# A change to a kernel

A Trainium2 kernel in raw Bass. Each change is traced through the code before it is run; then its result is given, and at the end why.

## The inputs

From the reference program:

~~~python
D_MODEL = 1024
BATCH = 1
SEQ = 256
DEPTH = 2
CTX_LEN = 256
GRID_W = 64
N_EVEN = (DEPTH + 1) // 2
N_ODD = DEPTH // 2
EPS = 1e-6
LRU_WIDTH = D_MODEL
LRU_BLOCKS = 16
LRU_BLOCK = LRU_WIDTH // LRU_BLOCKS
LRU_C = 8.0
CONV_WIDTH = 4
CONV_LEFT = 2
DN_HEADS = 8
DN_DK = 128
DN_DV = 128
DN_CHUNK = 64
DN_QKV = DN_HEADS * (2 * DN_DK + DN_DV)
GATE_COL_SCALE = 0.1
EVEN_SPLITS = [LRU_WIDTH, 2 * LRU_WIDTH, 2 * LRU_WIDTH + DN_QKV, 2 * LRU_WIDTH + DN_QKV + DN_HEADS * DN_DV,
               2 * LRU_WIDTH + DN_QKV + DN_HEADS * DN_DV + 2 * DN_HEADS]
EVEN_IN_COLS = 2 * LRU_WIDTH + DN_QKV + DN_HEADS * DN_DV + 4 * DN_HEADS
EVEN_MIX = LRU_WIDTH + DN_HEADS * DN_DV
N_Q_HEADS = 8
N_KV_HEADS = 4
Q_PER_KV = N_Q_HEADS // N_KV_HEADS
HEAD_DIM = 128
ROPE_AXIS_DIM = HEAD_DIM // 2
ROPE_THETA = 10000.0
Q_BLOCK = 128
ATT_COLS = (N_Q_HEADS + 2 * N_KV_HEADS) * HEAD_DIM
D_FF = 4 * D_MODEL
kernel_name = 'hybrid_rglru_gdn_gqa_prefix_dit'
F32 = jnp.float32
~~~

The reference program's inputs, by name, type and shape:

~~~text
x: float32 [1, 256, 1024]
c: float32 [1, 1024]
ctx: float32 [1, 256, 1024]
c_ctx: float32 [1024]
norm_mix_g: float32 [2, 1024]
norm_mlp_g: float32 [2, 1024]
w_mod: float32 [2, 1024, 6144]
b_mod: float32 [2, 6144]
mlp_w1: float32 [2, 1024, 4096]
mlp_w2: float32 [2, 4096, 1024]
even_w_in: float32 [1, 1024, 6176]
lru_conv_w: float32 [1, 4, 1024]
lru_conv_b: float32 [1, 1024]
lru_w_a: float32 [1, 2, 16, 64, 64]
lru_b_a: float32 [1, 2, 1024]
lru_w_i: float32 [1, 2, 16, 64, 64]
lru_b_i: float32 [1, 2, 1024]
lru_lambda: float32 [1, 2, 1024]
dn_conv_w: float32 [1, 4, 3072]
dn_a_log: float32 [1, 2, 8]
dn_dt_bias: float32 [1, 2, 8]
dn_norm_g: float32 [1, 128]
even_w_out: float32 [1, 2048, 1024]
attn_w_qkv: float32 [1, 1024, 2048]
attn_q_norm_g: float32 [1, 128]
attn_k_norm_g: float32 [1, 128]
attn_w_o: float32 [1, 1024, 1024]
final_norm_g: float32 [1024]
~~~

## The kernel

This version passes the check below. Parts that the changes do not touch are left out, as marked.

~~~python
from contextlib import ExitStack
import numpy as np
import concourse.bass as bass
from concourse import mybir
F32 = mybir.dt.float32
F32R = mybir.dt.float32r
ACT = mybir.ActivationFunctionType
ALU = mybir.AluOpType
ENG = mybir.EngineType
P = 128
D = 1024
KT = D // P
T = 512
# ... lines 14 to 20 left out
UNIT_K, UNIT_C = 4, 256
RAW, SPLIT = 4, 2
MOD_BATCH, MOD_ALL = 8, 48
PRIME_SPLIT, PRIME_EVAC, PRIME_SLOT, PRIME_MOD, PRIME_HID = 4, 4, 2, 4, 4
CONST_AT = {}
def make_consts():
    i = np.arange(P)
    row, col = i[:, None], i[None, :]
    parts = [("ident", row == col), ("ones", np.ones((P, P))), ("le", row <= col), ("ge", row >= col),
# ... lines 30 to 65 left out
def segments():
    segs = [("xr", "w_in", 0, 8, 0, 2), ("qkv", "w_in", 2048, 8, 0, 6), ("z", "w_in", 5120, 8, 0, 2),
            ("yr", "w_in", 1024, 8, 0, 2), ("out", "w_out", 0, 16, 0, 2)]
# ... lines 69 to 76 left out
SEG = {}
ORDER = []
def plan():
    unit = pair = up = 0
    for name, w, c0, kt, kr, bodies in segments():
        s = dict(name=name, w=w, c0=c0, kt=kt, kr=kr, bodies=bodies, unit=unit, pair=pair, upp=kt // UNIT_K, up=up)
        SEG[name] = s
# ... lines 84 to 89 left out
def build(nc, a, out):
    ctx = ExitStack()
    with ctx:
# ... lines 93 to 107 left out
        xT = place("xT", [KT, T])
# ... lines 109 to 123 left out
        sp_p = place("sp_p", [sp_n])
        gate_bias = place("gate_bias", [2, 16])
        lru_c = sp_x[:, 64:80]
        mod_off = base[0]
        base[0] += 16384
        free = base[0]
        KB = 1024
        def F(name, kb, shape, dt=F32):
            return at(name, free + int(kb * KB), shape, dt)
        qkv = F("qkv", 0, [24, T])
        xc = F("xc", 48, [8, T])
        siluz = F("siluz", 64, [8, T])
        gy = F("gy", 80, [8, T])
        h_hi = F("h_hi", 96, [KT, T], F32R)
        h_lo = F("h_lo", 112, [KT, T], F32R)
        assert free + 128 * KB <= nc.sbuf_usable_end
        xin = F("xin", 32, [NT, D])
        rowsA = F("rowsA", 48, [P])
        rowsB = F("rowsB", 48.5, [P])
        rowsC = F("rowsC", 49, [P])
        wg = F("wg", 64, [8, 32])
# ... lines 145 to 150 stand in the diff
        relu = F("relu", 64, [4, T])
        hid_hi = F("hid_hi", 0, [16, T], F32R)
        hid_lo = F("hid_lo", 32, [16, T], F32R)
        mix_hi = F("mix_hi", 0, [16, T], F32R)
        mix_lo = F("mix_lo", 80, [16, T], F32R)
        d_n = F("d_n", 80, [2, 4, P])
        d_t = F("d_t", 84, [2, 4, P])
        d_tt = F("d_tt", 88, [2, 4, P])
        d_at = F("d_at", 92, [2, 4, P])
        d_gu = F("d_gu", 96, [2, 4, P])
        d_vd = F("d_vd", 96, [2, 4, P])
        d_dt = F("d_dt", 100, [2, 4, P])
        d_vn = F("d_vn", 100, [2, 4, P])
        d_eg = F("d_eg", 104, [2, 4, P])
        d_qd = F("d_qd", 108, [2, 4, P])
        d_s = F("d_s", 112, [2, 4, P])
        d_r = F("d_r", 116, [2, 4, P])
        d_pc = F("d_pc", 120, [2, 4, P // 2])
        sq2 = F("sq2", 112, [2, T])
        rt2 = F("rt2", 116, [2, T])
        rs2 = F("rs2", 120, [2, T])
# ... lines 172 to 184 left out
        y_out = F("y_out", 0, [KT, T - CTX])
# ... lines 186 to 191 left out
        bank = [ctx.enter_context(nc.psum_tensor(f"bank{i}", [P, 512], F32)) for i in range(8)]
        MODB, X0, X1, X2 = 4, 5, 6, 7
        def C(name):
            lo_, hi_ = CONST_AT[name]
            return cst[:, lo_:hi_]
# ... lines 197 to 228 left out
        s_gate = sem("s_gate")
        s_gps = sem("s_gps")
# ... lines 231 to 238 left out
        l2 = {x: sem(f"l2_{x}") for x in ("sq", "ss", "rs", "out")}
        dnn = {x: sem(f"dnn_{x}") for x in ("sq", "ss", "rs", "out")}
        qkn = {x: sem(f"qkn_{x}") for x in ("sq", "ss", "rs", "out")}
        s_mix_hi = sem("s_mix_hi")
        s_mix_lo = sem("s_mix_lo")
# ... lines 244 to 266 left out
        for n in ("mix0", "mlp0", "mix1", "mlp1", "fin"):
            norm_sems[n] = {x: sem(f"{n}_{x}") for x in ("sq", "ss", "rt", "t", "hi", "lo")}
# ... lines 269 to 274 left out
        BA, BB, BC = (0, 2), (1, 3), (X0, X1)
# ... lines 276 to 293 left out
        def _(sp):
# ... lines 295 to 331 left out
            for s in ORDER:
                if s["name"] == "z":
                    sp.wait_ge(s_lzero, 1)
                    for d in range(2):
                        for g, name in enumerate(("lru_w_a", "lru_w_i")):
# ... lines 337 to 369 left out
        def _(act):
            def split_hi(u, j):
                act.wait_ge(raw_in[j % RAW], u_count(u, j))
                act.wait_ge(slot_free, u + 1)
                act.activation(w_hi[:, j % SPLIT], raw[:, j % RAW], ACT.Copy).then_inc(hi_ready, 1)
            def u_count(u, j):
                return (u - (j % RAW)) * (16 // RAW) + 16
            def mod_copy(b):
# ... lines 378 to 380 left out
                act.activation(mod_row[:, :], bank[mod_bank(b)][:, :], ACT.Copy).then_inc(mod_rows, 1)
# ... lines 382 to 394 left out
            def segment(s, last=False):
                per_body = 2 * s["upp"]
                name = s["name"]
                def evac(it, pair):
# ... lines 399 to 401 left out
                    for t in range(2):
                        tl = it * 4 + (2 * pair + t)
                        ps = tile_ps(pair, t)
                        if name == "xr":
                            act.activation(dyn(xc, tl), ps, ACT.Identity, bias=dynv("conv_b", tl),
                                           scale=dynv("conv_w", tl + 16)).then_inc(tap, 1)
                        if name == "qkv":
                            act.activation(dyn(qkv, tl), ps, ACT.Copy, scale=dynv("dn_conv", tl + 48)).then_inc(tap, 1)
                        if name == "z":
                            act.activation(dyn(siluz, tl), ps, ACT.Silu).then_inc(act_evac, 1)
                        if name == "yr":
# ... lines 413 to 417 left out
                        if name == "q":
                            act.activation(dyn(q1, tl), tile_ps(pair, t, T - CTX), ACT.Copy).then_inc(act_evac, 1)
                        if name in "kv" and len(name) == 1:
                            act.activation(dyn(k1 if name == "k" else v1, tl), ps, ACT.Copy).then_inc(act_evac, 1)
                def after(it, pair):
                    if name == "qkv":
                        for t in range(2):
                            wait_alone(evac_done, it * 4 + (2 * s["pair"] + 2 * pair + t + 1 + PRIME_EVAC))
                            d_ = dyn(qkv, it * 4 + (2 * pair + t))
                            act.activation(d_, d_, ACT.Silu).then_inc(s_silu, 1)
                    if name.startswith("up"):
                        n0 = 0 if "0" == name[2] else CTX
                        for t in range(2):
                            wait_alone(s_sq, it * 4 + (s["up"] + 2 * pair + t + 1))
                            act.activation(bass_tok(hid_hi, it * 4 + (2 * pair + t), n0), relu[:, 2 * pair + t, n0:T],
                                           ACT.Copy).then_inc(s_hid, 1)
                def body(it, ahead):
# ... lines 435 to 438 left out
                    if name.startswith("up"):
                        after(it, 0)
# ... lines 441 to 443 left out
                    if name == "qkv":
                        after(it, 0)
                    evac(it, 1)
                    after(it, 1)
# ... lines 448 to 454 left out
            def norm(sems_, layer, which, c0, before=None):
                n = T - c0
                segs = [x for x in SEGS if x[1] >= c0]
                for k in range(KT):
                    if before:
                        act.wait_ge(evac_done, 2 * SEG[before]["pair"] + k + 1 + PRIME_EVAC)
                    act.activation(n_sq[:, k, 0:n], xT[:, k, c0:T], ACT.Square).then_inc(sems_["sq"], 1)
                act.preload_act_table_set("natural_log_exp_and_others")
                act.wait_ge(sems_["ss"], KT)
                alink(act.activation(n_rt[:, 0:n], bank[X0][:, 0:n], ACT.Ln, scale=1.0 / D, bias=C("eps")))
                act.activation(n_rs[:, 0:n], n_rt[:, 0:n], ACT.Exp, scale=-0.5).then_inc(sems_["rt"], 1)
                if which is None:
                    return
                if before is None:
                    mod_copy(0)
                    split_hi(0, 0)
                    split_hi(1, 1)
                for k in range(KT):
                    act.wait_ge(sems_["t"], k + 1)
                    for v, t0, t1 in segs:
                        sh = modv[:, layer, 3 * which, k, v:v + 1]
                        act.activation(h_hi[:, k, t0:t1], n_t[:, k % 4, t0 - c0:t1 - c0], ACT.Identity, bias=sh)\
                           .then_inc(sems_["hi"], 1)
            act.wait_ge(s_vec, 1)
            act.activation(cs[:, :, 0:2].rearrange("p k v -> p v k"), V("c_ctx", 0, 16).rearrange("p (v k) -> p v k", v=2),
                           ACT.Silu).then_inc(s_cs, 1)
            for k in range(0, KT, 2):
                act.wait_ge(s_xps, k + 1)
                act.activation(xT[:, k], bank[X1][:, :], ACT.Copy).then_inc(s_xa, 1)
            act.wait_ge(s_xa, 4)
            act.wait_ge(s_xd, 4)
            norm(norm_sems["mix0"], 0, 0, 0)
# ... lines 487 to 504 stand in the diff
                act.wait_ge(s_lps, t_ + 1)
                if t_ >= 2:
                    act.wait_ge(l_out, t_ - 1)
                for d in range(2):
                    for g, (buf, bn) in enumerate(((l_a, "b_a"), (l_i, "b_i"))):
                        act.activation(buf[:, 2 * (t_ % 2) + d], bank[2 * d + g][:, :], ACT.Sigmoid,
                                       bias=V(bn, 8 * d + t_)).then_inc(l_sig, 1)
            gates(0)
            for t_ in range(8):
                act.wait_ge(l_sig, 4 * (t_ + 1))
                for d in range(2):
                    j, cc = 2 * (t_ % 2) + d, lru_c[:, 8 * d + t_:8 * d + t_ + 1]
                    act.activation(l_t[:, j], l_a[:, j], ACT.Tanh, scale=cc).then_inc(link_a, 1)
                for d in range(2):
                    acount[0] += 1
                    j, cc = 2 * (t_ % 2) + d, lru_c[:, 8 * d + t_:8 * d + t_ + 1]
                    act.wait_ge(link_a, acount[0])
                    act.activation(l_a[:, j], l_a[:, j], ACT.Exp, scale=cc).then_inc(l_exp, 1)
                if t_ == 6:
                    mod_copy(1)
                if t_ < 7:
                    gates(t_ + 1)
# ... lines 527 to 533 stand in the diff
                        if i >= 2:
                            act.wait_ge(sems_["ss"], i - 1)
                        x_, n = tiles[i]
                        act.activation(sq2[:, i % 2, 0:n], x_, ACT.Square).then_inc(sems_["sq"], 1)
                    if i >= 1:
                        j = i - 1
                        n = tiles[j][1]
                        act.wait_ge(sems_["ss"], j + 1)
                        if j >= 2:
# ... lines 543 to 548 stand in the diff
            mod_copy(2)
            rstd(l2, [(qkv[:, t_], T) for t_ in range(16)], 1.0)
            mod_copy(3)
            def flat(ap):
                return ap.rearrange("p a c -> p (a c)")
            def tokens(i):
                act.wait_ge(p_tok, i + 1)
                act.activation(flat((v_tok, k_tok)[i % 4 // 2][:, i % 2]), bank[X2][:, :], ACT.Copy).then_inc(a_tok, 1)
            def decays(q):
                g = q % 2
                act.wait_ge(p_dt, q + 1)
                if q >= 2:
                    act.wait_ge(v_s, q - 1)
                act.activation(flat(d_dt[:, g]), bank[BA[g]][:, :], ACT.Exp)
                act.activation(flat(d_eg[:, g]), bank[BB[g]][:, :], ACT.Exp).then_inc(a_dt, 1)
            def pairs(q):
                act.wait_ge(p_x1, q + 1)
                act.activation(flat(d_t[:, q % 2]), bank[BB[q % 2]][:, :], ACT.Copy).then_inc(a_t1, 1)
            tokens(0)
            tokens(1)
            decays(0)
            pairs(0)
            for q in range(HALVES + 1):
                this, tail, prep = q < HALVES, q >= 1, q + 1 < HALVES
                if q == MOD_TURN:
                    mod_copy(4)
                for l in range(len(LEVELS)):
                    if this and l in (2, 4) and q % 4 == 0:
                        tokens(q + 1 + l // 2)
                    if prep and l in (2, 4) and q % 4 == 3:
                        tokens(q + l // 2)
                    if this:
                        act.wait_ge(p_x, lev(q, l))
                        act.activation(flat(d_tt[:, q % 2]), bank[BB[q % 2]][:, :], ACT.Copy).then_inc(a_tt, 1)
                    if l == 1 and tail:
                        g, h0, st, n = half(q - 1)
                        if st % 2 == 0:
                            act.wait_ge(p_o, q)
                            act.activation(qkv[:, 16 + h0:20 + h0, n * P:(n + 1) * P],
                                           bank[BB[g]][:, :].rearrange("p (a c) -> p a c", a=4), ACT.Copy).then_inc(a_o, 1)
                    if l == 2 and prep:
                        decays(q + 1)
                    if l == 4 and prep:
                        pairs(q + 1)
# ... lines 593 to 604 stand in the diff
                norm(norm_sems[nm], layer, 1, 0 if layer == 0 else CTX, ("out", "wo")[layer])
                for half in (0, 1):
                    segment(SEG[f"up{layer}{half}"])
                    segment(SEG[f"down{layer}{half}"], last and half == 1)
            mlp(0, False)
            norm(norm_sems["mix1"], 1, 0, 0, "down01")
            for nm in ("q", "k", "v"):
                segment(SEG[nm])
            act.wait_ge(act_evac, 32)
            rstd(qkn, [(q1[:, h], T - CTX) for h in range(8)] + [(k1[:, h], T) for h in range(4)], 1.0 / P)
            for h in range(4):
                act.wait_ge(p_v1, h + 1)
                act.activation(v1_tok[:, h].rearrange("p a c -> p (a c)"), bank[(X2, 3)[h % 2]][:, :], ACT.Copy).then_inc(a_v1, 1)
            def heads_out(h):
                act.wait_ge(p_pv, 2 * h + 2)
                act.activation(att_hi[:, h, CTX:T], bank[(X0, X1)[h % 2]][:, 0:T - CTX], ACT.Copy).then_inc(a_ah, 1)
            for i in range(17):
                if i < 16:
                    act.wait_ge(v_mx, i + 1)
                    if i >= 2:
                        act.wait_ge(p_pt, i - 1)
                    act.activation(prob[:, i % 2], bank[i % 2][:, :], ACT.Exp, scale=float(P) ** -0.5,
                                   bias=smx[:, 1, i:i + 1], accum_out=smx[:, 2, i:i + 1]).then_inc(a_ex, 1)
                if i >= 1:
# ... lines 629 to 632 left out
                    act.activation(probT[:, j % 2].rearrange("p a c -> p (a c)"), bank[2 + j % 2][:, :], ACT.Copy).then_inc(a_pt, 1)
# ... lines 634 to 636 left out
            segment(SEG["wo"])
            mlp(1, True)
            norm(norm_sems["fin"], 1, None, CTX, "down11")
            for i in range(4):
                act.wait_ge(p_y, i + 1)
                act.activation(o_tok[:, i // 2, (i % 2) * 512:(i % 2) * 512 + 512], bank[i][:, :], ACT.Copy).then_inc(a_y, 1)
        @block.vector
        def _(dve):
# ... lines 645 to 651 left out
            def split_lo(u, j):
                dve.wait_ge(hi_ready, u + 1)
                dve.tensor_tensor(w_lo[:, j % SPLIT], raw[:, j % RAW], w_hi[:, j % SPLIT].bitcast(F32),
                                  ALU.subtract).then_inc(split_done, 1)
# ... lines 656 to 659 left out
            def segment(s, last=False):
                per_body = 2 * s["upp"]
                name = s["name"]
                def evac(it, pair):
                    ps_done = it * per_body + (s["unit"] + (pair + 1) * s["upp"] + PRIME_SLOT)
                    if name in ("xr", "qkv"):
                        buf, cn, nt_, base_, cb = (xc, "conv_w", 8, 0, 0) if name == "xr" else (qkv, "dn_conv", 24, 8, 24)
                        cb = 2 * s["pair"]
                        for n, (j, o0, i0, w_) in enumerate(((1, 1, 0, 255), (0, 2, 0, 254), (3, 0, 1, 255))):
# ... lines 669 to 681 left out
                    elif name in ("z", "yr", "q", "k", "v"):
# ... lines 683 to 685 left out
                    elif name.startswith("up"):
# ... lines 687 to 692 left out
                        for t in range(2):
                            dve.wait_ge(s_hid, it * 4 + (s["up"] + 2 * pair + t + 1))
                            tl = it * 4 + (2 * pair + t)
                            dve.tensor_tensor(dyn(hid_lo, tl, n0), relu[:, 2 * pair + t, n0:T],
                                              dyn(hid_hi, tl, n0).bitcast(F32), ALU.subtract).then_inc(hid_done, 1)
# ... lines 698 to 726 left out
            def act_base(name):
                return {"z": SEG["z"]["pair"], "yr": SEG["z"]["pair"]}.get(name, SEG["q"]["pair"] - 8)
# ... lines 729 to 741 left out
            def norm(sems_, layer, which, c0):
                n = T - c0
                segs = [x for x in SEGS if x[1] >= c0]
                dve.wait_ge(sems_["rt"], 1)
                if which is None:
                    return
                def scaled(k):
                    if k >= 4:
                        dve.wait_ge(sems_["lo"], k - 3)
                    for i, (v, t0, t1) in enumerate(segs):
# ... lines 752 to 754 left out
                    ins.then_inc(sems_["t"], 1)
                def low(k):
                    dve.wait_ge(sems_["hi"], len(segs) * (k + 1))
                    for v, t0, t1 in segs:
                        ins = dve.scalar_tensor_tensor(out=h_lo[:, k, t0:t1], in0=n_t[:, k % 4, t0 - c0:t1 - c0],
                                                       scalar=modv[:, layer, 3 * which, k, v:v + 1],
                                                       in1=h_hi[:, k, t0:t1].bitcast(F32), op0=ALU.add, op1=ALU.subtract)
                    ins.then_inc(sems_["lo"], 1)
                scaled(0)
                scaled(1)
                for k in range(KT):
                    if k + 2 < KT:
                        scaled(k + 2)
                    low(k)
            dve.wait_ge(s_rows, 1)
            dve.tensor_copy(vec[:, 0:P], bank[X0][:, 0:P])
            dve.tensor_copy(vec[:, VEC_B:VEC_B + VEC_B_ROWS], bank[X0][:, P:P + VEC_B_ROWS])
            dve.tensor_copy(vec[:, VEC_C:VEC_C + 96], bank[X0][:, 2 * P:2 * P + 96]).then_inc(s_vec, 1)
            for k in range(1, KT, 2):
                dve.wait_ge(s_xps, k + 1)
                dve.tensor_copy(xT[:, k], bank[X2][:, :]).then_inc(s_xd, 1)
            dve.wait_ge(s_vec, 1)
            evac_mod(0)
            make_gain(0, 0)
            split_lo(0, 0)
            split_lo(1, 1)
            norm(norm_sems["mix0"], 0, 0, 0)
            dve.wait_ge(s_gate, 1)
# ... lines 783 to 796 stand in the diff
            link(dve.tensor_tensor(sp_b[:, :], sp_a[:, :], sp_a[:, :], ALU.mult))
            link(dve.tensor_scalar(sp_p[:, :], sp_b[:, :], 1.0 / 17, None, ALU.mult))
            for n in range(15, 1, -2):
                link(dve.scalar_tensor_tensor(out=sp_p[:, :], in0=sp_p[:, :], scalar=1.0 / n, in1=sp_b[:, :], op0=ALU.add,
                                              op1=ALU.mult))
            link(dve.scalar_tensor_tensor(out=sp_p[:, :], in0=sp_p[:, :], scalar=1.0, in1=sp_a[:, :], op0=ALU.add, op1=ALU.mult))
            link(dve.tensor_scalar(sp_x[:, :], sp_x[:, :], 0.0, None, ALU.max))
            link(dve.scalar_tensor_tensor(out=sp_x[:, :], in0=sp_p[:, :], scalar=2.0, in1=sp_x[:, :], op0=ALU.mult, op1=ALU.add))
            link(dve.scalar_tensor_tensor(out=g_log[:, :, :], in0=sp_x[:, 0:64].rearrange("p (n c) -> p n c", c=16), scalar=-1.0,
                                          in1=gate_bias[:, 1, :].unsqueeze(1).to_broadcast([P, NT, 16]), op0=ALU.mult,
                                          op1=ALU.mult))
            dve.tensor_scalar(lru_c, lru_c, -LRU_C, None, ALU.mult).then_inc(s_gate, 1)
            segment(SEG["yr"])
            for t_ in range(8):
                if t_ == 7:
                    evac_mod(1)
                j = 2 * (t_ % 2)
                both = slice(j, j + 2)
                dve.wait_ge(l_exp, 2 * (t_ + 1))
                link(dve.tensor_tensor(l_q[:, both], l_a[:, both], l_a[:, both], ALU.mult))
                dve.scalar_tensor_tensor(out=l_t[:, both], in0=l_q[:, both], scalar=1.0, in1=l_t[:, both], op0=ALU.add,
                                         op1=ALU.mult).then_inc(l_w, 1)
                link(dve.tensor_tensor(l_i[:, both], l_i[:, both], xc[:, t_].unsqueeze(1).to_broadcast([P, 2, T]), ALU.mult))
                dve.wait_ge(l_sqrt, t_ + 1)
                link(dve.tensor_tensor(l_i[:, both], l_i[:, both], l_t[:, both], ALU.mult))
                dve.tensor_tensor_scan(l_q[:, j], l_a[:, j], l_i[:, j], 0.0, ALU.mult, ALU.add)
                j += 1
                link(dve.tensor_tensor_scan(l_q[:, j, CTX - 1::-1], l_a[:, j, CTX - 1::-1], l_i[:, j, CTX - 1::-1],
                                            0.0, ALU.mult, ALU.add))
                link(dve.tensor_tensor_scan(l_q[:, j, T - 1:CTX - 1:-1], l_a[:, j, T - 1:CTX - 1:-1],
# ... lines 827 to 833 stand in the diff
                dve.wait_ge(l2["rs"], t_ + 1)
                dve.scalar_tensor_tensor(out=qkv[:, t_], in0=qkv[:, t_], scalar=float(P) ** -0.5 if t_ < 8 else 1.0,
                                         in1=rs2[:, t_ % 2], op0=ALU.mult, op1=ALU.mult).then_inc(l2["out"], 1)
            evac_mod(3)
            def cols(buf, q):
                g, h0, st, n = half(q)
                return buf[:, n, 8 * g + h0:8 * g + h0 + 4].unsqueeze(2).to_broadcast([P, 4, P])
            def mask(name, w_=P):
                return C(name).unsqueeze(1).to_broadcast([P, 4, w_])
            def ps4(b_, c0_=0, w_=P):
                return bank[b_][:, c0_:c0_ + 4 * w_].rearrange("p (a c) -> p a c", a=4)
            def log_gates(q):
                g, h0, st, n = half(q)
                if st == 0:
                    link(dve.memset(d_s[:, g], 0.0))
                if q >= 2:
                    dve.wait_ge(p_s, q - 1)
                dve.tensor_tensor(d_gu[:, g], mask(("le", "ge")[g]), cols(g_log, q), ALU.mult).then_inc(v_gu, 1)
            def system(q):
                g, h0, st, n = half(q)
                dve.wait_ge(a_dt, q + 1)
# ... lines 855 to 860 left out
            def pairs(q):
# ... lines 862 to 864 left out
                dve.tensor_tensor(d_tt[:, g], mask("ident"), d_r[:, g], ALU.subtract).then_inc(v_tt, 1)
# ... lines 866 to 868 left out
            def decayed_q(q):
                g, h0, st, n = half(q)
                dve.tensor_tensor(d_qd[:, g], qkv[:, h0:h0 + 4, n * P:(n + 1) * P], d_eg[:, g], ALU.mult)
# ... lines 872 to 890 left out
            def add_output(q):
# ... lines 892 to 894 left out
                y_ = qkv[:, 16 + h0:20 + h0, n * P:(n + 1) * P]
# ... lines 896 to 914 left out
            for q in range(HALVES + 1):
                this, tail, prep = q < HALVES, q >= 1, q + 1 < HALVES
                g = q % 2
                for l, s_ in enumerate(LEVELS):
# ... lines 919 to 932 left out
                    if l == 5 and prep:
                        masked_scores(q + 1)
                    if this:
                        dve.wait_ge(p_tp, lev(q, l))
                        y_ = half_cols(d_t, g, None, s_)
                        x_ = bank[BA[g]][:, 256:512].rearrange("p (b s) -> p b s", s=s_)
                        dve.tensor_tensor(y_, y_, x_, ALU.subtract).then_inc(v_t, 1)
                    if l == 0 and tail:
                        values(q - 1)
                    if l == 1 and tail and half(q - 1)[2] % 2 == 1:
                        add_output(q - 1)
                    if l == 1 and q == MOD_TURN:
                        evac_mod(4)
                    if l == 3 and prep:
                        pairs(q + 1)
                    if l == 4 and prep:
                        decayed_q(q + 1)
            evac_mod(5)
            make_gain(0, 1)
            make_gain(1, 0)
            make_gain(1, 1)
# ... lines 954 to 968 stand in the diff
                for half in (0, 1):
                    segment(SEG[f"up{layer}{half}"])
                    segment(SEG[f"down{layer}{half}"], last and half == 1)
            mlp(0, False)
            norm(norm_sems["mix1"], 1, 0, 0)
            for nm in ("q", "k", "v"):
                segment(SEG[nm])
            for i in range(12):
                dve.wait_ge(qkn["rs"], i + 1)
                y_, n, gn = (q1[:, i], T - CTX, "q_g") if i < 8 else (k1[:, i - 8], T, "k_g")
                dve.scalar_tensor_tensor(out=y_, in0=y_, scalar=V(gn), in1=rs2[:, i % 2, 0:n], op0=ALU.mult, op1=ALU.mult)\
                   .then_inc(qkn["out"], 1)
            dve.wait_ge(s_rope, 16)
            for i in range(6):
                b_ = i % 2
                y_ = q1[:, 2 * i:2 * i + 2, :] if i < 4 else k1[:, 2 * i - 8:2 * i - 6, CTX:T]
                cos, sin = (C(x).unsqueeze(1).to_broadcast([P, 2, T - CTX]) for x in ("cos", "sin"))
                dve.tensor_tensor(rope_a[:, b_], y_, cos, ALU.mult)
                dve.wait_ge(p_rot, i + 1)
                link(dve.tensor_tensor(rope_b[:, b_], bank[b_][:, :].rearrange("p (a c) -> p a c", a=2), sin, ALU.mult))
                dve.tensor_tensor(y_, rope_a[:, b_], rope_b[:, b_], ALU.add).then_inc(v_rope, 1)
            def head_low(h):
                dve.wait_ge(a_ah, h + 1)
                dve.tensor_tensor(att_lo[:, h, CTX:T], bank[(X0, X1)[h % 2]][:, 0:T - CTX], att_hi[:, h, CTX:T].bitcast(F32),
                                  ALU.subtract).then_inc(v_al, 1)
# ... lines 994 to 1005 left out
            segment(SEG["wo"])
            mlp(1, True)
            norm(norm_sems["fin"], 1, None, CTX)
            for k in range(KT):
# ... lines 1010 to 1012 left out
        def _(pe):
            pe.sem_inc(slot_free, PRIME_SLOT)
            pe.sem_inc(mod_used, PRIME_MOD)
            def mod_unit(m, j, chunk_in_half, col):
                pe.wait_ge(mod_in[j % RAW], (m - (j % RAW)) * (16 // RAW) + 16)
                r0 = 32 * chunk_in_half
                for k in range(UNIT_K):
                    kk = (j % 2) * UNIT_K + k
                    mm = pe.matmul(bank[mod_bank(m // (2 * MOD_BATCH))][r0:r0 + 32, col:col + UNIT_C], cs[:, kk], raw[:, j % RAW, k],
                                   start=(kk == 0), stop=(kk == KT - 1), tile_position=(0, r0))
                mm.then_inc(mod_used, 1)
            def mod_flip(b):
                pe.wait_ge(mod_rows, b + 1)
                for i in range(4):
                    mm = pe.transpose(bank[mod_bank(b)][:, i * P:(i + 1) * P], mod_row[:, i * P:(i + 1) * P], C("ident"))
                mm.then_inc(mod_t, 1)
# ... lines 1029 to 1036 left out
            def segment(s, hi, lo, n0, ready=None):
                per_body = 2 * s["upp"]
                kt = s["kt"]
                def body(it, first):
                    for j in range(per_body):
                        pair, part = j // s["upp"], j % s["upp"]
                        pe.wait_ge(split_done, it * per_body + (s["unit"] + j + 1 + PRIME_SPLIT))
                        if part == 0:
                            pe.wait_ge(evac_done, it * 4 + (2 * (s["pair"] + pair) + 2))
                        for k in range(UNIT_K):
                            kk = part * UNIT_K + k
                            if first and pair == 0:
                                ready(kk)
                            for t in range(2):
                                for n, (w, h) in enumerate(((w_hi, hi), (w_hi, lo), (w_lo, hi))):
                                    mm = pe.matmul(bank[2 * pair + t][:, 0:T - n0], w[:, j % SPLIT, k, t * P:(t + 1) * P],
                                                   h[:, kk, n0:T], start=(kk == 0 and n == 0), stop=(kk == kt - 1 and n == 2))
                        mm.then_inc(slot_free, 1)
                if ready:
                    body(0, True)
                with nc.Fori(1 if ready else 0, s["bodies"], engines=[ENG.PE]) as it:
                    body(it, False)
            def normed(name):
                return lambda k: pe.wait_ge(norm_sems[name]["lo"], k + 1)
            def sumsq(sems_, n):
                for k in range(KT):
                    pe.wait_ge(sems_["sq"], k + 1)
                    pe.matmul(bank[X0][:, 0:n], C("ones"), n_sq[:, k, 0:n], start=(k == 0), stop=(k == KT - 1))\
                      .then_inc(sems_["ss"], 1)
            pe.wait_ge(s_in, 18 * 16)
            pe.transpose(bank[X0][:, 0:P], rowsA[:, :], C("ident"))
            pe.transpose(bank[X0][:, P:P + VEC_B_ROWS], rowsB[0:VEC_B_ROWS, :], C("ident")[0:VEC_B_ROWS, 0:VEC_B_ROWS])
            pe.transpose(bank[X0][:, 2 * P:2 * P + 96], rowsC[0:96, :], C("ident")[0:96, 0:96]).then_inc(s_rows, 1)
            pe.wait_ge(s_x, 48)
            for k in range(KT):
                if k >= 2:
                    pe.wait_ge((s_xa, s_xd)[k % 2], k // 2)
                for n in range(NT):
                    mm = pe.transpose(bank[(X1, X2)[k % 2]][:, n * P:(n + 1) * P], xin[:, n, k * P:(k + 1) * P], C("ident"))
                mm.then_inc(s_xps, 1)
            pe.wait_ge(s_cs, 1)
            pe.wait_ge(s_xd, 4)
            sumsq(norm_sems["mix0"], T)
            pe.wait_ge(s_cs, 2)
            mod_filler(2 * MOD_BATCH)
# ... lines 1082 to 1096 stand in the diff
                    pe.matmul(bank[X1][:, n * 16 + 8 * d:n * 16 + 8 * d + 8], C(("le", "ge")[d]), rhs, start=True, stop=True)
                    mm = pe.matmul(bank[X1][:, 64 + n * 16 + 8 * d:64 + n * 16 + 8 * d + 8], C(("gt", "lt")[d]), rhs,
                                   start=True, stop=True)
            mm.then_inc(s_gps, 1)
            pe.wait_ge(s_lin, 8 * 16)
            pe.wait_ge(evac_done, 2 * SEG["out"]["pair"] + PRIME_EVAC)
            for t_ in range(8):
                if t_ >= 1:
                    pe.wait_ge(l_sig, 4 * t_)
                for d in range(2):
                    for g in range(2):
                        mm = pe.matmul(bank[2 * d + g][:, :], lru_w[:, 2 * d + g, t_], xc[:, t_], start=True, stop=True)
                mm.then_inc(s_lps, 1)
# ... lines 1110 to 1124 stand in the diff
            mod_flip(3)
            pe.wait_ge(v_s0, 1)
            pe.wait_ge(s_mod, 3)
            def feat(tile0, a_, q):
                g, h0, st, n = half(q)
                return qkv[:, tile0 + h0 + a_, n * P:(n + 1) * P]
            def four(b_, lhsT, rhs, c0_=0, w_=P):
                for a_ in range(4):
                    mm = pe.matmul(bank[b_][:, c0_ + a_ * w_:c0_ + (a_ + 1) * w_], lhsT(a_), rhs(a_), start=True, stop=True)
                return mm
            def tokens(i):
                q = i // 4 * 4
                g, h0, st, n = half(q)
                n += i % 2
                if i:
                    pe.wait_ge(a_tok, i)
                if i % 4 < 2 and q:
                    pe.wait_ge(v_r, q)
                for a_ in range(4):
                    mm = pe.transpose(bank[X2][:, a_ * P:(a_ + 1) * P],
                                      qkv[:, (16, 8)[i % 4 // 2] + h0 + a_, n * P:(n + 1) * P], C("ident"))
                mm.then_inc(p_tok, 1)
            def decays(q):
# ... lines 1148 to 1152 left out
                pe.matmul(bank[BA[g]][:, :], C(("gt", "lt")[g]), gu, start=True, stop=True)
                pe.matmul(bank[BB[g]][:, :], C("ones"), gu, start=True, stop=True).then_inc(p_dt, 1)
# ... lines 1155 to 1161 left out
            def pairs(q):
                pe.wait_ge(v_tt, q + 1)
                for a_ in range(4):
                    mm = pe.transpose(bank[BB[q % 2]][:, a_ * P:(a_ + 1) * P], d_tt[:, q % 2, a_], C("ident"))
                mm.then_inc(p_x1, 1)
# ... lines 1167 to 1180 left out
            def flip(q, l):
# ... lines 1182 to 1184 left out
                for a_ in range(4):
                    mm = pe.transpose(bank[BB[q % 2]][:, a_ * P:(a_ + 1) * P], d_t[:, q % 2, a_], C("ident"))
                mm.then_inc(p_x, 1)
# ... lines 1188 to 1192 left out
            def outputs(q):
                g = q % 2
                pe.wait_ge(v_vn, q + 1)
                for a_ in range(4):
                    o_ = bank[BB[g]][:, a_ * P:(a_ + 1) * P]
                    pe.matmul(o_, d_vn[:, g, a_], d_at[:, g, a_], start=True, stop=False)
                    mm = pe.matmul(o_, d_s[:, g, a_], d_qd[:, g, a_], start=False, stop=True)
                mm.then_inc(p_o, 1)
# ... lines 1201 to 1213 left out
            for q in range(HALVES + 1):
                this, tail, prep = q < HALVES, q >= 1, q + 1 < HALVES
                for l in range(len(LEVELS)):
# ... lines 1217 to 1226 left out
                            tokens(q + l // 2)
                        else:
                            mod_filler(1)
                    if l == 3 and prep:
                        k_k(q + 1)
                    if l == 5 and prep:
                        k_state(q + 1)
                    if this:
                        flip(q, l)
                    if l == 0 and q == MOD_TURN:
                        mod_flip(4)
                    elif l == 0 and this:
                        mod_filler(1)
                    if l == 1 and tail:
                        state(q - 1)
                    if l == 2 and prep:
                        decays(q + 1)
                    if l == 3 and prep:
                        k_q(q + 1)
                    if l == 4 and prep:
                        pairs(q + 1)
# ... lines 1248 to 1256 stand in the diff
                for half in (0, 1):
                    s_ = SEG[f"up{layer}{half}"]
                    segment(s_, h_hi, h_lo, n0, normed(nm) if half == 0 else None)
                    segment(SEG[f"down{layer}{half}"], hid_hi, hid_lo, n0,
                            lambda k: pe.wait_ge(hid_done, s_["up"] + k + 1 + PRIME_HID))
            mlp(0, False)
            sumsq(norm_sems["mix1"], T)
            segment(SEG["q"], h_hi, h_lo, CTX, normed("mix1"))
            segment(SEG["k"], h_hi, h_lo, 0)
            segment(SEG["v"], h_hi, h_lo, 0)
            sums(qkn, [T - CTX] * 8 + [T] * 4)
            pe.wait_ge(act_evac, 32)
            for h in range(4):
                if h >= 2:
                    pe.wait_ge(a_v1, h - 1)
                for n in range(NT):
                    mm = pe.transpose(bank[(X2, 3)[h % 2]][:, n * P:(n + 1) * P], v1[:, h, n * P:(n + 1) * P], C("ident"))
                mm.then_inc(p_v1, 1)
            pe.wait_ge(qkn["out"], 12)
            for i in range(6):
                if i >= 2:
                    pe.wait_ge(v_rope, i - 1)
                y_ = q1[:, 2 * i:2 * i + 2, :] if i < 4 else k1[:, 2 * i - 8:2 * i - 6, CTX:T]
                pe.matmul(bank[i % 2][:, :], C("rot"), y_, start=True, stop=True).then_inc(p_rot, 1)
# ... lines 1281 to 1287 left out
            def attend(i):
# ... lines 1289 to 1292 left out
                for n in range(NT):
                    mm = pe.matmul(bank[(X0, X1)[h % 2]][:, qt * P:(qt + 1) * P], v1_tok[:, h // 2, n], probT[:, i % 2, n],
                                   start=(n == 0), stop=(n == NT - 1))
                mm.then_inc(p_pv, 1)
            scores(0)
            for i in range(16):
# ... lines 1299 to 1303 left out
                for n in range(NT):
                    mm = pe.transpose(bank[2 + i % 2][:, n * P:(n + 1) * P], prob[:, i % 2, n * P:(n + 1) * P], C("ident"))
                mm.then_inc(p_pt, 1)
# ... lines 1307 to 1310 left out
            segment(SEG["wo"], att_hi, att_lo, CTX)
            mlp(1, True)
            sumsq(norm_sems["fin"], T - CTX)
            pe.wait_ge(v_y, KT)
            for i in range(4):
                for j in range(4):
                    mm = pe.transpose(bank[i][:, j * P:(j + 1) * P], y_out[:, 4 * (i % 2) + j, (i // 2) * P:(i // 2 + 1) * P],
                                      C("ident"))
                mm.then_inc(p_y, 1)
# ... lines 1320 to 1337 left out
~~~

## The check

Each version is built for the chip and then run in the instruction-level simulator with its race detector on. The run must end, and the outputs must be finite and agree with the reference within bounds. A version can fail by a data race, a semaphore race, a deadlock, NaN or inf, wrong values, a read of memory that it has not written, or a refusal by the build. The simulator fills memory that was never written with NaN and refuses most reads of bytes that still belong to an earlier tile.

## Change 1, to the kernel above

~~~diff
--- before.py
+++ after.py
@@ -145,6 +145,7 @@
         wg_hi = F("wg_hi", 65, [8, 32], F32R)
         wg_lo = F("wg_lo", 66, [8, 32], F32R)
         n_sq = F("n_sq", 112, [KT, T])
+        gate_f = F("gate_f", 68, [T])
         n_t = F("n_t", 72, [4, T])
         n_rt = F("n_rt", 84, [T])
         n_rs = F("n_rs", 86, [T])
@@ -487,18 +488,20 @@
             act.wait_ge(s_x, 48)
             act.activation(wg_hi[:, :, :], wg[:, :, :], ACT.Copy).then_inc(s_gate, 1)
             segment(SEG["xr"])
+            act.wait_ge(s_gps, 1)
+            act.activation(gate_f[0:32, :], bank[X1][0:32, :], ACT.Copy).then_inc(s_gate, 1)
             segment(SEG["qkv"])
-            act.wait_ge(s_gps, 1)
+            act.wait_ge(s_gps, 2)
             gp = bank[X1][:, 0:NT * 32].rearrange("p (n c) -> p n c", c=32)
             act.activation(gate_raw[:, :, :], gp, ACT.Copy).then_inc(s_gate, 1)
-            act.wait_ge(s_gate, 3)
+            act.wait_ge(s_gate, 4)
             act.activation(beta[:, :, :], gate_raw[:, :, 0:16], ACT.Sigmoid)
             segment(SEG["z"])
-            act.wait_ge(s_gate, 4)
+            act.wait_ge(s_gate, 5)
             act.activation(sp_b[:, :], sp_a[:, :], ACT.Exp, scale=-1.0)
             act.activation(gate_bias[:, 1, :], gate_bias[:, 1, :], ACT.Exp).then_inc(s_gate, 1)
             segment(SEG["yr"])
-            act.wait_ge(s_gps, 2)
+            act.wait_ge(s_gps, 3)
             act.activation(neg_eg[:, :, :], bank[X1][:, 0:64].rearrange("p (n c) -> p n c", c=16), ACT.Exp)
             act.activation(e_rest[:, :, :], bank[X1][:, 64:128].rearrange("p (n c) -> p n c", c=16), ACT.Exp).then_inc(s_gate, 1)
             def gates(t_):
@@ -527,7 +530,7 @@
                 act.wait_ge(l_w, t_ + 1)
                 x_ = l_t[:, 2 * (t_ % 2):2 * (t_ % 2) + 2]
                 act.activation(x_, x_, ACT.Sqrt, scale=-1.0).then_inc(l_sqrt, 1)
-            def rstd(sems_, tiles, scale):
+            def rstd(sems_, tiles, scale, after=None):
                 act.preload_act_table_set("natural_log_exp_and_others")
                 for i in range(len(tiles) + 1):
                     if i < len(tiles):
@@ -543,6 +546,8 @@
                             act.wait_ge(sems_["out"], j - 1)
                         alink(act.activation(rt2[:, j % 2, 0:n], bank[(X0, X1)[j % 2]][:, 0:n], ACT.Ln, scale=scale, bias=C("eps")))
                         act.activation(rs2[:, j % 2, 0:n], rt2[:, j % 2, 0:n], ACT.Exp, scale=-0.5).then_inc(sems_["rs"], 1)
+                        if after and j >= 1:
+                            after(j - 1)
             act.wait_ge(l_out, 8)
             act.wait_ge(evac_done, 2 * SEG["out"]["pair"] + PRIME_EVAC)
             act.wait_ge(s_silu, 24)
@@ -593,12 +598,13 @@
             mod_copy(5)
             act.wait_ge(v_o, 8)
             act.wait_ge(v_s, 16)
-            for t_ in range(16):
-                if t_ == 8:
-                    rstd(dnn, [(qkv[:, 16 + h], T) for h in range(8)], 1.0 / P)
-                if t_ >= 8:
-                    act.wait_ge(dnn["out"], t_ - 8 + 1)
-                act.activation(mix_hi[:, t_], xc[:, t_] if t_ < 8 else qkv[:, 8 + t_], ACT.Copy).then_inc(s_mix_hi, 1)
+            for t_ in range(8):
+                act.activation(mix_hi[:, t_], xc[:, t_], ACT.Copy).then_inc(s_mix_hi, 1)
+            def mix_head(h):
+                act.wait_ge(dnn["out"], h + 1)
+                act.activation(mix_hi[:, 8 + h], qkv[:, 16 + h], ACT.Copy).then_inc(s_mix_hi, 1)
+            rstd(dnn, [(qkv[:, 16 + h], T) for h in range(8)], 1.0 / P, mix_head)
+            mix_head(7)
             segment(SEG["out"])
             def mlp(layer, last):
                 nm = f"mlp{layer}"
@@ -783,14 +789,14 @@
             dve.tensor_tensor(wg_lo[:, :, :], wg[:, :, :], wg_hi[:, :, :].bitcast(F32), ALU.subtract).then_inc(s_gate, 1)
             segment(SEG["xr"])
             segment(SEG["qkv"])
-            dve.wait_ge(s_gate, 3)
+            dve.wait_ge(s_gate, 4)
             link(dve.tensor_tensor(sp_x[:, 0:64].rearrange("p (n c) -> p n c", c=16), gate_raw[:, :, 16:32],
                                    gate_bias[:, 0, :].unsqueeze(1).to_broadcast([P, NT, 16]), ALU.add))
             link(dve.tensor_scalar(sp_x[:, 64:80], V("lam", 0, 16), -1.0, None, ALU.mult))
             dve.scalar_tensor_tensor(out=sp_a[:, :], in0=sp_x[:, :], scalar=-1.0, in1=sp_x[:, :], op0=ALU.mult,
                                      op1=ALU.max).then_inc(s_gate, 1)
             segment(SEG["z"])
-            dve.wait_ge(s_gate, 5)
+            dve.wait_ge(s_gate, 6)
             link(dve.tensor_scalar(sp_a[:, :], sp_b[:, :], 2.0, None, ALU.add))
             link(dve.reciprocal(sp_a[:, :], sp_a[:, :]))
             link(dve.tensor_tensor(sp_a[:, :], sp_a[:, :], sp_b[:, :], ALU.mult))
@@ -827,7 +833,7 @@
                                             l_i[:, j, T - 1:CTX - 1:-1], l_q[:, j, 0:1], ALU.mult, ALU.add))
                 link(dve.tensor_tensor(l_q[:, j - 1], l_q[:, j - 1], l_q[:, j], ALU.add))
                 dve.tensor_tensor(xc[:, t_], l_q[:, j - 1], gy[:, t_], ALU.mult).then_inc(l_out, 1)
-            dve.wait_ge(s_gate, 7)
+            dve.wait_ge(s_gate, 8)
             link(dve.tensor_scalar(neg_eg[:, :, :], neg_eg[:, :, :], -1.0, None, ALU.mult))
             evac_mod(2)
             for t_ in range(16):
@@ -954,15 +960,18 @@
             for t_ in range(8):
                 dve.wait_ge(s_mix_hi, t_ + 1)
                 dve.tensor_tensor(mix_lo[:, t_], xc[:, t_], mix_hi[:, t_].bitcast(F32), ALU.subtract).then_inc(s_mix_lo, 1)
+            def mix_head(h):
+                dve.wait_ge(s_mix_hi, 9 + h)
+                dve.tensor_tensor(mix_lo[:, 8 + h], qkv[:, 16 + h], mix_hi[:, 8 + h].bitcast(F32), ALU.subtract)\
+                   .then_inc(s_mix_lo, 1)
             for h in range(8):
                 dve.wait_ge(dnn["rs"], h + 1)
                 y_ = qkv[:, 16 + h]
                 link(dve.scalar_tensor_tensor(out=y_, in0=y_, scalar=V("dn_g"), in1=rs2[:, h % 2], op0=ALU.mult, op1=ALU.mult))
                 dve.tensor_tensor(y_, y_, siluz[:, h], ALU.mult).then_inc(dnn["out"], 1)
-            for h in range(8):
-                dve.wait_ge(s_mix_hi, 9 + h)
-                dve.tensor_tensor(mix_lo[:, 8 + h], qkv[:, 16 + h], mix_hi[:, 8 + h].bitcast(F32), ALU.subtract)\
-                   .then_inc(s_mix_lo, 1)
+                if h >= 1:
+                    mix_head(h - 1)
+            mix_head(7)
             segment(SEG["out"])
             def mlp(layer, last):
                 norm(norm_sems[f"mlp{layer}"], layer, 1, 0 if layer == 0 else CTX)
@@ -1082,15 +1091,18 @@
             mod_flip(0)
             segment(SEG["xr"], h_hi, h_lo, 0, normed("mix0"))
             pe.wait_ge(s_gate, 2)
+            for k in range(KT):
+                for i, (w, h) in enumerate(((wg_hi, h_hi), (wg_hi, h_lo), (wg_lo, h_hi))):
+                    mm = pe.matmul(bank[X1][0:32, :], w[:, k], h[:, k], start=(k == 0 and i == 0), stop=(k == KT - 1 and i == 2))
+            mm.then_inc(s_gps, 1)
+            segment(SEG["qkv"], h_hi, h_lo, 0)
+            pe.wait_ge(s_gate, 3)
             for n in range(NT):
-                for k in range(KT):
-                    for i, (h, w) in enumerate(((h_hi, wg_hi), (h_hi, wg_lo), (h_lo, wg_hi))):
-                        mm = pe.matmul(bank[X1][:, n * 32:n * 32 + 32], h[:, k, n * P:(n + 1) * P], w[:, k],
-                                       start=(k == 0 and i == 0), stop=(k == KT - 1 and i == 2))
+                mm = pe.transpose(bank[X1][:, n * 32:n * 32 + 32], gate_f[0:32, n * P:(n + 1) * P], C("ident")[0:32, 0:32])
             mm.then_inc(s_gps, 1)
-            for nm in ("qkv", "z", "yr"):
+            for nm in ("z", "yr"):
                 segment(SEG[nm], h_hi, h_lo, 0)
-            pe.wait_ge(s_gate, 6)
+            pe.wait_ge(s_gate, 7)
             for n in range(NT):
                 for d in range(2):
                     rhs = g_log[:, n, 8 * d:8 * d + 8]
@@ -1110,15 +1122,17 @@
                 if t_ == 7:
                     mod_flip(1)
                 mod_filler((3, 3, 3, 3, 4, 4, 4, 8)[t_])
+            def tile_sum(sems_, i, n):
+                pe.wait_ge(sems_["sq"], i + 1)
+                if i >= 2:
+                    pe.wait_ge(sems_["rs"], i - 1)
+                pe.matmul(bank[(X0, X1)[i % 2]][:, 0:n], C("ones"), sq2[:, i % 2, 0:n], start=True, stop=True)\
+                  .then_inc(sems_["ss"], 1)
             def sums(sems_, widths, filler=0):
                 for i, n in enumerate(widths):
-                    pe.wait_ge(sems_["sq"], i + 1)
-                    if i >= 2:
-                        pe.wait_ge(sems_["rs"], i - 1)
-                    pe.matmul(bank[(X0, X1)[i % 2]][:, 0:n], C("ones"), sq2[:, i % 2, 0:n], start=True, stop=True)\
-                      .then_inc(sems_["ss"], 1)
+                    tile_sum(sems_, i, n)
                     mod_filler(filler)
-            pe.wait_ge(s_gate, 7)
+            pe.wait_ge(s_gate, 8)
             mod_flip(2)
             sums(l2, [T] * 16, 1)
             pe.wait_ge(l2["rs"], 16)
@@ -1248,9 +1262,11 @@
                     if l == 5 and prep:
                         first_product(q + 1, 0)
             mod_flip(5)
-            sums(dnn, [T] * 8)
-            pe.wait_ge(s_mix_lo, 16)
-            segment(SEG["out"], mix_hi, mix_lo, 0)
+            def mixed(k):
+                pe.wait_ge(s_mix_lo, k + 1)
+                for h in ((), (), (0,), (1,), (2,), (3,), (4, 5), (6, 7))[k] if k < 8 else ():
+                    tile_sum(dnn, h, T)
+            segment(SEG["out"], mix_hi, mix_lo, 0, mixed)
             def mlp(layer, last):
                 nm, n0 = f"mlp{layer}", 0 if layer == 0 else CTX
                 sumsq(norm_sems[nm], T - n0)
~~~

### Trace

1. Hunks in the diff's order.
 - Buffers: `gate_f` [T] fp32 at free+68 KB, 2 KiB.
 - ACT gates: new copy `bank[X1][0:32, :]` to `gate_f`, an extra `s_gate` increment, later `s_gate`/`s_gps` waits raised by one.
 - ACT `rstd`: optional callback `after(j - 1)`.
 - ACT mix: the 16-trip loop becomes 8 copies, `rstd` with `mix_head`, then `mix_head(7)`.
 - DVE gates: waits 3, 5, 7 become 4, 6, 8.
 - DVE mix: the low parts of heads are interleaved, one head behind.
 - PE gates: product turned round (`wg` stationary, `h` moving), then four transposes after qkv; waits renumbered.
 - PE sums: `tile_sum` split out of `sums`.
 - PE mix: `mixed(k)` as `ready` of the out segment, replacing `sums(dnn, ...)` and the wait for `s_mix_lo` 16.

2. `gate_f` covers 68 to 70 KB. `wg`, `wg_hi` and `wg_lo` end at 67; `n_t` starts at 72. It lies in `siluz` (64 to 80), tile 2. Can a Silu write strike it while PE still reads? PE reads it in the transposes, which increment `s_gps` to 2; ACT does `act.wait_ge(s_gps, 2)` before `segment(SEG["z"])`, and ACT itself writes `siluz`. That orders write after read. During qkv the other printed buffers are `qkv` 0–48, `xc` 48–64, h 96–128. Lines 172 to 184 of the buffer list are left out; the printed names show no clash.

3. `s_gate` by hand: `wg_hi` 1 (ACT), `wg_lo` 2 (DVE, after its wait 1), `gate_f` 3 (ACT, after `s_gps` 1, which PE raises after its wait 2), `gate_raw` 4 (ACT), `sp_a` 5 (DVE, after wait 4), the `gate_bias` Exp 6 (ACT, after 5), `lru_c` 7 (DVE, after 6), `e_rest` 8 (ACT, after `s_gps` 3, PE after 7). Each increment depends on the one before, so no wait can be met by another increment. Printed waits are PE 2, 3, 7, 8; ACT 4, 5; DVE 1, 4, 6, 8: all match. `s_gps` has three increments and ACT waits 1, 2, 3.

4. The turned product. Stationary `w[:, k]` is [128, 32], moving `h[:, k]` is [128, 512]; the output is 32 partitions by 512 fp32, exactly one bank. Both are F32R, as before with the roles swapped. `start` is set only at k=0, i=0 and `stop` at k=7, i=2: 24 products in one group. The three pairs are hi·hi, hi·lo and lo·hi, the same terms as the old code. All of h is written, because xr's `normed("mix0")` waited on `lo` up to 8 in its first body.

5. Is X1 free for it? Its earlier users are the x transposes, and ACT's copies of them precede `s_gate` 1 on ACT's queue. ACT reads the result after `s_gps` 1, whose increment rides on the last matmul. PE writes X1 again only after `pe.wait_ge(s_gate, 3)`, which is the completion of that read. Meanwhile qkv writes banks 0 to 3 only.

6. The transposes: `gate_f[0:32, n*P:(n+1)*P]` is [32, 128], identity [32, 32], output [128, 32] at columns 32n. This is the shape rule of the `rowsB` transposes. Columns 0 to 127 are all written, so `gp` reads nothing stale. The Trainium skill's PSUM page says a start clears written bits for the whole bank but not data; nothing here accumulates after a neighbour's start, so earlier columns survive. Only partitions 0 to 31 of `gate_f` are read, the ones ACT wrote.

7. Could the new ACT wait before qkv lock up? PE needs xr's splits, the evacuations of xr's first body and `s_gate` 2 to raise `s_gps` 1. ACT has issued xr's splits and taps by then, and DVE issues `wg_lo` before its xr segment. No cycle.

8. ACT and DVE on the heads. ACT trip i=1 gives rs 1 (j=0), no callback. At i=2, j=1: rs 2, then `mix_head(0)` waits `out` 1, which DVE h=0 raises after rs 1; `s_mix_hi` becomes 9. DVE h=1 raises `out` 2 and then `mix_head(0)` waits 9: met. Middle, j=4: rs 5, `mix_head(3)` waits `out` 4; DVE h=3 raised it before its own wait for 11, which ACT's `mix_head(2)` had already given. Last: j=7 calls `mix_head(6)`, then `mix_head(7)` waits `out` 8, and DVE's final wait is 16. The `rs2` reuse keeps its `out` j−1 wait.

9. PE during heads. `mixed(0)` and `mixed(1)` wait only for `s_mix_lo` 1 and 2; the first eight low parts need no PE sum. Tiles: k=2 gives 0, k=3 gives 1, k=4 gives 2, k=5 gives 3, k=6 gives 4 and 5, k=7 gives 6 and 7. The table has eight entries and every tile appears once. Tile 2 waits sq 3 (ACT i=2, after ss 1) and rs 1. Tile 5 waits sq 6, issued at i=5 after j=3's ss 4 (tile 3), and rs 4. Tile 7 waits sq 8 (i=7) and rs 6, from j=5, needing ss 6. Every need is an earlier tile.

10. Do the weight splits close a cycle? Sums lie in kk 2 to 7, units 0 and 1 of out, and PE waits `split_done` for both. ACT's out segment comes only after `rstd`. The pre-split answers this: `split_hi(0, 0)`, `split_hi(1, 1)` precede xr and each segment then runs two units ahead, so the yr segment already split out's units 0 and 1 into the two slots. The segment bodies' lines for this are left out; the initial pair and `SPLIT = 2` show the lead. Had a sum been placed at kk 8, unit 2 would have blocked; none is. At kk ≥ 8 PE waits `s_mix_lo` 9 to 16, which now need no further PE work.

11. Early writes to banks 0 and 1. Formerly all mixing came first; now PE starts them after `s_mix_lo` 1. Is a delta-rule read of those banks still open? DVE's first low part stands behind its whole loop, and its `s_mix_hi` wait is on ACT's copy, behind ACT's loop and `v_o` 8, `v_s` 16. The vector and scalar queues are FIFO, as the Trainium skill's PSUM page states, so those reads come before the increments. The sums use X0 and X1, separate banks, so their starts clear none of the out group's bits.

12. SBUF there: `mix_hi` 0–32 covers the q and k tiles, `mix_lo` 80–112, `sq2` from 112, v tiles 32–48: disjoint. PE reads `mix_hi[k]`, `mix_lo[k]` only after `s_mix_lo` k+1, which itself follows `s_mix_hi` k+1. `sq2` keeps its `ss` i−1 wait. With `ready`, the body is peeled and `Fori(1, 2)` runs the second, as xr already does.

13. Forecast: no fault found. The riskiest access is PE's early write to banks 0 and 1 with the sums inside the segment; `pe.wait_ge(s_mix_lo, k + 1)` closes the banks, and the two-unit split lead closes the deadlock. The rest of the risk is in left-out lines. A pass is expected.

Verdict before the run: it passes the check (chance of passing: 87 in 100).

### Result

The version passed the check.

## Why change 1 passed

A near version deadlocked:

~~~text
DeadlockException: Deadlock detected!
simulate(): machine quiescent with 17 timeline(s) still parked — deadlock:
  core 0 I-10465: parked on SemWait { wait: SyncWait { sync_type: semaphore, id: 118, ant_name: Some("split_done"), wait_mode: sem_ge_imm, wait_value: Some(55), wait_reg: None }, receive_overhead_ns: 12 }
  core 0 I-14195: parked on SemWait { wait: SyncWait { sync_type: semaphore, id: 96, ant_name: Some("barrier_Pool_Activation_PE_DVE_SP_gather"), wait_mode: sem_ge_imm, wait_value: Some(4), wait_reg: None }, receive_overhead_ns: 8 }
[cut]
~~~

From that version to this one:

~~~diff
--- before.py
+++ after.py
@@ -1265,6 +1265,6 @@
             def mixed(k):
                 pe.wait_ge(s_mix_lo, k + 1)
-                if 4 <= k < 12:
-                    tile_sum(dnn, k - 4, T)
+                for h in ((), (), (0,), (1,), (2,), (3,), (4, 5), (6, 7))[k] if k < 8 else ():
+                    tile_sum(dnn, h, T)
             segment(SEG["out"], mix_hi, mix_lo, 0, mixed)
             def mlp(layer, last):
~~~

The riskiest place is `mixed(k)`, which issues the head sums inside the out segment. ACT leaves `rstd` only after `dnn["ss"]` reaches 8, and the splits of out's third unit follow in `segment(SEG["out"])`. PE must therefore issue all eight sums before it waits for that unit.

The table `((), (), (0,), (1,), (2,), (3,), (4, 5), (6, 7))[k] if k < 8` puts every tile at kk 2 to 7, in units 0 and 1. The printed two-slot pre-split points to those units having been split before `rstd`.

The near version used `4 <= k < 12`, so tiles 4 to 7 fell at kk 8 to 11, in unit 2. Before that unit PE waits for `split_done` at unit + 2 + 1 + 4. With xr, qkv, z and yr taking 12 bodies of 4 units, out starts at unit 48, so the value is 55. The message parks I-10465 on exactly `split_done` 55. ACT's Ln for tile 4 needs ss 5, PE sits at 55, and unit 2's split lies behind ACT's `rstd`: a cycle. The printed part of the message names no ACT instruction, so that half is likely, read from the code. The barrier wait is likely engines that had already finished.

The rule comes from the code: queue order plus these waits.

On a chip. No chip run of this version is shown, and a pass in the simulator leaves that open.

The trace in hindsight. The forecast was right. Step 10 decided it: "Had a sum been placed at kk 8, unit 2 would have blocked" is the near version's fault, and `split_done` 55 confirms it. Recounted: 24 products in step 4, `s_gate` 1 to 8, the `s_mix_hi` values 9, 11 and 16, tile 5's rs 4 and tile 7's ss 6 all hold. Step 10's two-unit lead rested partly on left-out lines of the ACT segment, and step 2's overlap check on the left-out buffer list. The simulator pass settles, for the simulator only, that units 0 and 1 were split in time and that no race arose on `gate_f`.

To carry over. When one engine's work is moved into a segment that waits on another engine's lookahead, count how many units are ready before that other engine blocks, and check that everything it waits for is issued within those units.
